# A change to a kernel

A Trainium2 kernel in raw Bass. Each change is traced through the code before it is run; then its result is given, and at the end why.

## The inputs

From the reference program:

~~~python
D_MODEL = 1024
BATCH = 1
SEQ = 256
DEPTH = 1
MIX_WIDTH = D_MODEL
MLA_WIDTH = MIX_WIDTH // 2
RET_WIDTH = MIX_WIDTH - MLA_WIDTH
MLA_HEADS = 4
MLA_NOPE_DIM = 128
MLA_ROPE_DIM = 64
MLA_QK_DIM = MLA_NOPE_DIM + MLA_ROPE_DIM
MLA_V_DIM = MLA_WIDTH // MLA_HEADS
MLA_Q_RANK = 256
MLA_KV_RANK = 128
Q_BLOCK = 128
RET_HEADS = 4
RET_HEAD_DIM = RET_WIDTH // RET_HEADS
RET_CHUNK = 128
MEM_TOKENS = 256
CROSS_HEADS = 4
CROSS_HEAD_DIM = D_MODEL // CROSS_HEADS
N_GROUPS = 4
EXPERTS_PER_GROUP = 8
N_EXPERTS = N_GROUPS * EXPERTS_PER_GROUP
TOP_K = 2
EXPERT_FF = 256
ROPE_BASE = 10000.0
EPS = 1e-6
NEG_INF = -1e30
IN_SPLITS = (MLA_Q_RANK, MLA_KV_RANK, MLA_ROPE_DIM, RET_WIDTH, RET_WIDTH, RET_WIDTH, RET_WIDTH)
IN_COLS = sum(IN_SPLITS)
D_RNN = D_MODEL
RG_HEADS = 4
RG_BLOCK = D_RNN // RG_HEADS
RG_C = 8.0
CONV4_WIDTH = 4
D_CONV = D_MODEL
CONV3_WIDTH = 3
D_FF = ((8 * D_MODEL + 3 * 256 - 1) // (3 * 256)) * 256
PLE_DIM = 256
W_IN = sum(IN_SPLITS_2)
def setup_inputs(seed=0):
    out = dict(first_inputs(seed))
    for name, value in second_inputs(seed + 1).items():
        if name != "x":
            out[name + "_2"] = value
    return out
def setup_inputs(seed=0):
    import zlib
    import numpy as np
    out = dict(_drawn_inputs(seed))
    spreads = {}
    factors = {'mla_q_norm_g': 7.698,
     'mla_kv_norm_g': 8.0,
     'mla_q_qk_g': 8.0,
     'mla_k_qk_g': 8.0,
     'ret_gn_g': 12.741,
     'cross_norm_g': 8.0,
     'mem_norm_g': 4.609,
     'cross_q_qk_g': 4.7,
     'cross_k_qk_g': 5.085,
     'b_rg_r_2': 200.0,
     'b_rg_i_2': 200.0,
     'g_ple_2': 200.0,
     'moe_norm_g': 8.0,
     'router_b_group': 8.0,
     'router_b_expert': 8.0,
     'g_mix_2': 8.0,
     'conv4_b_2': 64.0,
     'w_rg_r_2': 64.0,
     'w_rg_i_2': 38.0,
     'lru_lambda_2': 50.064,
     'g_ffn_2': 47.667,
     'p_2': 8.0,
     'conv4_w_2': 8.0,
     'w_ple_gate_2': 8.0,
     'w_ple_2': 8.0}
    for name, (base, spread) in spreads.items():
        noise = np.random.default_rng([zlib.crc32(name.encode()), seed]).standard_normal(out[name].shape)
        drawn = base * np.exp(spread * noise) if base else spread * noise
        out[name] = __import__('jax').numpy.asarray(drawn.astype(out[name].dtype))
    for name, factor in factors.items():
        out[name] = (out[name] * factor).astype(out[name].dtype)
    return out
~~~

## The kernel

This version passes the check below. Parts that the changes do not touch are left out, as marked.

~~~python
from contextlib import ExitStack
import numpy as np
import concourse.bass as bass
from concourse import mybir
F32 = mybir.dt.float32
F32R = mybir.dt.float32r
I32 = mybir.dt.int32
ALU = mybir.AluOpType
ACT = mybir.ActivationFunctionType
AX = mybir.AxisListType.X
P = 128
D = 1024
T = 2
KD = D // P
# ... lines 15 to 20 left out
GROUPS, PER_GROUP = 4, 8
EXPERTS = GROUPS * PER_GROUP
# ... lines 23 to 25 left out
STRIP = 32
QUAD = P // STRIP
QUADS = EXPERTS // QUAD
QUAD_UNITS = 3 * QUAD
CHOICES = EXPERTS + GROUPS
# ... lines 31 to 35 left out
def constants():
# ... lines 37 to 46 left out
    inv = [np.float32(10000.0) ** (-np.arange(n, dtype=np.float32) / np.float32(n)) for n in (ROPE // 2, RET // 2)]
    inv = np.broadcast_to(np.concatenate(inv), (P, 96))
    first = np.broadcast_to(np.arange(PER_GROUP, 0, -1), (P, PER_GROUP))
    earlier = np.triu(np.ones((P, P)), 1) + OWN * np.eye(P)
    slots = np.broadcast_to(OWN + np.arange(STRIP), (P, STRIP))
    return np.concatenate([ident, first, slots, earlier, mask, decay, inv], 1).astype(np.float32)
MAGIC = 1.5 * 2.0 ** 23
PI_BELOW = 3.1415925
HEAD_LINKS = 15
OWN = 1024.0
KEPT_COLS = P + PER_GROUP + STRIP
SPENT_COLS = P + 2 * P + HEADS * 2 * P + 96
def two_pi_parts():
    left, parts = 2 * np.pi, []
    for _ in range(3):
        unit = 2.0 ** (np.floor(np.log2(left)) - 7)
        parts.append(float(np.floor(left / unit) * unit))
        left -= parts[-1]
    return parts + [float(np.float32(left))]
def build(nc, a, out):
    with ExitStack() as ctx:
        program(nc, a, out, ctx)
def program(nc, a, out, ctx):
    def sb(name, shape, dt=F32):
        return ctx.enter_context(nc.sbuf_tensor(name, shape, dt))
    sems = {}
    def sem(name):
        if name not in sems:
            sems[name] = ctx.enter_context(nc.semaphore(name))
        return sems[name]
    bank = [ctx.enter_context(nc.psum_tensor(f"bank{b}", [P, 512], F32)) for b in range(8)]
    def parts(*tensors):
        memory = ExitStack()
        made = [memory.enter_context(nc.sbuf_tensor(name, shape, dt)) for name, shape, dt in tensors]
        return memory, made
    stage = sb("stage", [P, RING, SLOT])
    split_memory, (w_hi, w_lo) = parts(("w_hi", [P, RING, SLOT], F32R), ("w_lo", [P, RING, SLOT], F32R))
    split_memory.close()
    whole = sb("whole", [P, 2 * RING, SLOT])
# ... lines 86 to 102 stand in the diff
    spent_memory.close()
    spent_unit = sb("spent_unit", [P, SLOT])
    earlier, mask = spent[:, 0:P], spent[:, P:3 * P]
    decay = spent[:, 3 * P:11 * P].rearrange("p (h q) -> p h q", h=HEADS)
    inv_freq = spent[:, 11 * P:]
    norm_g = sb("norm_g", [P, 7, KD])
    ret_g = sb("ret_g", [P, HEADS])
    MEM_G, ATTN_G, CROSS_G, MOE_G, MIX_G, FFN_G, PLE_G, RET_G = range(8)
    def gain_of(gain, k):
        return ret_g[:, k - HEADS:k - HEADS + 1] if gain == RET_G else norm_g[:, gain, k:k + 1]
    gather_g = sb("gather_g", [P, KD])
    qn_g = sb("qn_g", [P, 2])
    kvn_g = sb("kvn_g", [P, 1])
    nope_g = sb("nope_g", [P, 2])
    rope_g = sb("rope_g", [P, 2, ROPE])
    cqk_g = sb("cqk_g", [P, 2, 2])
    r_bias = sb("r_bias", [P, CHOICES])
    r_w = sb("r_w", [P, KD, CHOICES])
    pos_i = sb("pos_i", [P, T], I32)
    pos_f = sb("pos_f", [P, T])
    vec = sb("vec", [P, VEC_ROWS])
    conv4_w = vec[:, 0:4 * KD]
    conv3_w = vec[:, 4 * KD:7 * KD]
    conv4_b, half_br, half_bi, lam = (vec[:, (7 + n) * KD:(8 + n) * KD] for n in range(4))
    softplus2 = sb("softplus2", [P, KD])
    sums, inverse, rstd, half_rstd = (sb(n, [P, T]) for n in ("sums", "inverse", "rstd", "half_rstd"))
    ffn_scale = sb("ffn_scale", [P, T])
    result_sums = sb("result_sums", [P, T, 2])
    end_sums = sb("end_sums", [P, 2])
    q_scale = sb("q_scale", [P, T * HEADS])
    head_sums, head_inv, head_rstd = (sb(n, [P, 16]) for n in ("head_sums", "head_inv", "head_rstd"))
    lat_sums, lat_inv, lat_rstd = (sb(n, [P, 4]) for n in ("lat_sums", "lat_inv", "lat_rstd"))
    gn_stats = sb("gn_stats", [P, T * HEADS, 6])
    gn_mv = sb("gn_mv", [P, T * HEADS, 2])
    gn_inv, gn_rstd = sb("gn_inv", [P, T * HEADS]), sb("gn_rstd", [P, T * HEADS])
    top, neg_top, exp_sum, exp_inv = (sb(n, [P, 2 * T * HEADS]) for n in ("top", "neg_top", "exp_sum", "exp_inv"))
    lam_t = sb("lam_t", [P, 6, KD])
# ... lines 140 to 145 stand in the diff
    silu_t = sb("silu_t", [P, T, FF])
    silu_g = sb("silu_g", [P, T, FF])
    token_now = sb("token_now", [P, T, P], F32R)
    hiddenT = sb("hiddenT", [P, 2, P])
    gain_in, mem_gain_in = hidden[0:6 * KD + HEADS, 0, 0:P], silu_g[0:KD, 0, 0:P]
    def over_both(v):
        return v.unsqueeze(1).to_broadcast([P, 2, 256])
    def by_feature(v):
        return v.rearrange("p (f t) -> p f t", f=2)
    attention_memory = ExitStack()
    arena_words = 16896 + 384
    arena = attention_memory.enter_context(nc.sbuf_tensor("arena", [P, arena_words], F32))
    taken = [0]
    def part(words):
        at = taken[0]
        taken[0] += words
        assert taken[0] <= arena_words, taken[0]
        return arena[:, at:at + words]
    k_crossT = part(KD * 256).rearrange("p (j t) -> p j t", j=KD)
    v_cross = part(T * D).rearrange("p (t n) -> p t n", t=T)
    share1 = part(T * D)
    k_cross = share1.rearrange("p (t n) -> p t n", t=T)
    q_mla = share1[:, 0:T * 768].rearrange("p (t h d) -> p t h d", t=T, h=HEADS)
    scores = share1[:, 0:1536]
    q_cross = share1.rearrange("p (t n) -> p t n", t=T)
    share2 = part(2048)
    k_mla = share2[:, 0:1536].rearrange("p (t h d) -> p t h d", t=T, h=HEADS)
    probsT = share2[:, 0:1536].rearrange("p (h s) -> p h s", h=HEADS)
    v_mla = part(T * 512).rearrange("p (t h d) -> p t h d", t=T, h=HEADS)
    latent = part(T * 448).rearrange("p (t n) -> p t n", t=T)
    r_q = part(T * 512)
    r_k = part(T * 512)
    r_v = part(T * 512).rearrange("p (t n) -> p t n", t=T)
    r_gate = r_q.rearrange("p (t n) -> p t n", t=T)
    r_s0 = r_q.rearrange("p (h q) -> p h q", h=HEADS)
    r_s1 = r_k[:, 0:512].rearrange("p (h q) -> p h q", h=HEADS)
    rot_q, rot_k = (xs[:, t] for t in range(T))
    turned = part(4096)
    angle = turned[:, 3072:3072 + 4 * T * 96].rearrange("p (s n) -> p s n", s=4)
    r_qT, r_kT = (turned[:, n * 1024:(n + 1) * 1024].rearrange("p (h t) -> p h t", h=HEADS) for n in (0, 1))
    qT_n, qT_r, kT_n, kT_r = (turned[:, n * 1024:(n + 1) * 1024].rearrange("p (h t) -> p h t", h=HEADS) for n in range(4))
    kT_r = kT_r[:, 0:2]
    def by_pairs(v):
        return v.rearrange("p (n o) t -> p n o t", o=2)
    q_crossT = turned[:, 0:2048].rearrange("p (j t) -> p j t", j=KD)
    c_scores = share1.rearrange("p (t h m) -> p t h m", t=T, h=HEADS)
    c_probsT = share2.rearrange("p (t h m) -> p t h m", t=T, h=HEADS)
    qk_r = [xs[:, :, 256 * w:256 * w + 256].rearrange("p t (h d) -> p t h d", h=HEADS) for w in (0, 1)]
    attention_memory.close()
    embed = sb("embed", [P, T, D])
    recurrent_memory = ExitStack()
    def rb(name, shape, dt=F32):
        return recurrent_memory.enter_context(nc.sbuf_tensor(name, shape, dt))
    xpad = rb("xpad", [P, 2, 259])
    cpad = rb("cpad", [P, 2, 258])
    y_sq, y_in, y_tanh, c_in, q_inv, decay_a, u_in, states, gr_tanh, gc_tanh, merged = (
        rb(n, [P, 512]) for n in ("y_sq", "y_in", "y_tanh", "c_in", "q_inv", "decay_a", "u_in", "states", "gr_tanh",
                                  "gc_tanh", "merged"))
    rx, conv3, r_tanh, tau, i_tanh, root_tau = (
        rb(n, [P, 2, 256]) for n in ("rx", "conv3", "r_tanh", "tau", "i_tanh", "root_tau"))
    rx_hi, rx_lo = rb("rx_hi", [P, 512], F32R), rb("rx_lo", [P, 512], F32R)
    hT_hi, hT_lo = rb("hT_hi", [P, KD, 2 * P], F32R), rb("hT_lo", [P, KD, 2 * P], F32R)
    row_wide, scale_row, scale_row2 = rb("row_wide", [P, T, P])[:], rb("scale_row", [P, 256])[:], rb("scale_row2", [P, 256])[:]
    recurrent_memory.close()
    expert_memory = ExitStack()
    def eb(name, shape, dt=F32):
        return expert_memory.enter_context(nc.sbuf_tensor(name, shape, dt))
    over_values, over_scores = (eb(n, [P, SLOT])[:] for n in ("over_values", "over_scores"))
    raw_turned = eb("raw_turned", [P, KD, T * P])
# ... lines 215 to 231 stand in the diff
    def by_part(c, t):
        return kept[:, t, :, 64 * c:64 * c + 64].rearrange("p k q -> p q k")
    ple_gate = sb("ple_gate", [P, T, D])
    fin_g = sb("fin_g", [P, D])
    def columns(w, c0, n, h):
        return w.rearrange("(k p) n -> p k n", k=KD)[:, 4 * h:4 * h + 4, c0:c0 + n], 4 * n
    w_in, w_kv = a["w_in"][0], a["cross_w_kv"][0]
    before = []
    for c in range(4):
        before += [columns(w_kv, 512 * c, 512, h) for h in range(2)]
    U_LAT = len(before)
    before += [columns(w_in, 0, 448, h) for h in range(2)]
    U_RQ = len(before)
    for c in range(3):
        before += [columns(w_in, 448 + 512 * c, 512, h) for h in range(2)]
    U_RK, U_RV, U_UQ = U_RQ + 2, U_RQ + 4, U_RQ + 6
    before.append((a["mla_w_uq"][0].rearrange("(p k) n -> p (k n)", k=2), 1536))
    before.append((a["mla_w_ukv"][0], 1024))
    U_UKV, U_RG = U_UQ + 1, U_UQ + 2
    before += [columns(w_in, 448 + 512 * 3, 512, h) for h in range(2)]
    U_OUT = len(before)
    U_CQ, U_CO = U_OUT + 4, U_OUT + 8
    for w, halves_of in (("w_out", (1, 0)), ("cross_w_q", (0, 1)), ("cross_w_o", (0, 1))):
        for h in halves_of:
            before += [columns(a[w][0], 512 * c, 512, h) for c in range(2)]
    U_MOE = len(before)
    U_HEADS = U_MOE
    HEAD_GROUPS = (0, 1, 3, 4, None, 2, None, 5, 6)
    RX, GELU, C_CONV, X_CONV, RG_R, B_CONV, RG_I, G_R, G_C = range(9)
    UNITS_HEAD = len(HEAD_GROUPS)
    U_OUT2 = U_HEADS + UNITS_HEAD * HEADS
    U_FFN = U_OUT2 + 4
    FFN_BASE = U_FFN
    U_GATE = FFN_BASE + 3 * STEPS_FFN
    U_END = U_GATE + 4
    middle = []
    for h in range(2):
        for c in range(2):
            middle.append((a["w_out_2"][0].rearrange("(k p) n -> p k n", k=KD)[:, 4 * h:4 * h + 4, 512 * c:512 * c + 512], 2048))
# ... lines 271 to 410 left out
    def strip(j):
        return slice(STRIP * j, STRIP * j + STRIP)
# ... lines 413 to 424 left out
    for name in products:
        name, b = name if isinstance(name, tuple) else (name, 4 + (b + 1) % 4)
        where[name] = b, sum(at == b for at, _ in where.values())
# ... lines 428 to 453 left out
    small_loads += [
# ... lines 455 to 463 left out
        (r_bias[:, EXPERTS:], a["router_b_group"].to_broadcast([P, GROUPS])),
        (r_bias[:, 0:EXPERTS], a["router_b_expert"].to_broadcast([P, EXPERTS])),
        (r_w[:, :, EXPERTS:], a["router_w_group"][0].rearrange("(k p) n -> p k n", k=KD)),
        (r_w[:, :, 0:EXPERTS], a["router_w_expert"][0].rearrange("(k p) n -> p k n", k=KD)),
# ... lines 468 to 498 left out
    def turned_rows(name):
        return (hT_hi, hT_lo) if name == "mix" else (xT_hi, xT_lo)
    def high_ready(eng, name, n):
        eng.wait_ge(sem("xT_hi"), 4 * TURNED.index(name) + nth(TURN_ORDER.get(name, range(4)), n))
# ... lines 503 to 517 left out
    def routing(dve, then):
        tt, ts, stt = nc.vector.tensor_tensor, nc.vector.tensor_scalar, nc.vector.scalar_tensor_tensor
# ... lines 520 to 534 left out
            return v.unsqueeze(2).to_broadcast([P, rows, PER_GROUP])
        def by_token(v):
            return v.rearrange("p (t o) -> p t o", t=T)
        equal, hot1, weights, hot1_mine = (field(n) for n in range(4))
        best, best_logit, best_mine = small(0), small(1), small(2, T)
        group_sum, expert_sum, group_weight = small(3, T), small(4, T), small(5, T)
        group_hot = by_group(hot1)[:, :, GROUPS, 0:GROUPS]
        my_group = group_hot.unsqueeze(3).to_broadcast([P, T, GROUPS, PER_GROUP])
        marks = by_group(chosen[:])
        row_weight = first_weight.unsqueeze(1).to_broadcast([P, rows, PER_GROUP])
        def largest(dst, src):
            return nc.vector.tensor_reduce(dst, src, AX, ALU.max)
        def choose():
            score = flat_of(biased)
            for t in range(T):
                ins = stt(biased[:, t, 0:CHOICES], product(dve, f"router{t}")[:, 0:CHOICES], rstd[:, t:t + 1], r_bias[:], ALU.mult, ALU.add)
            ins.then_inc(sem("biased_ready"), 1)
            dve.wait_ge(sem("biased_ready"), 1)
            then(largest(best, by_row(score)))
            then(tt(by_row(equal), by_row(score), across(best), ALU.is_equal))
            then(tt(by_row(equal), by_row(equal), row_weight, ALU.mult))
            then(largest(best, by_row(equal)))
            then(tt(by_row(hot1), by_row(equal), across(best), ALU.is_equal))
            then(stt(score, hot1, -3e38, score, ALU.mult, ALU.add))
            ins = largest(best, by_row(score))
            tt(experts_of(weights), first_weight.unsqueeze(1).unsqueeze(1).to_broadcast([P, T, GROUPS, PER_GROUP]), my_group, ALU.mult)
            then(ins)
            ins = tt(by_row(equal), by_row(score), across(best), ALU.is_equal)
            tt(experts_of(hot1_mine), experts_of(hot1), my_group, ALU.mult)
            then(ins)
            then(tt(experts_of(equal), experts_of(equal), experts_of(weights), ALU.mult))
            rows_of = equal.rearrange("p (t e) -> p t e", t=T)[:, :, 0:EXPERTS]
            then(largest(best_mine, rows_of))
            then(tt(rows_of, rows_of, by_token(best_mine).to_broadcast([P, T, EXPERTS]), ALU.is_equal))
            tt(marks, experts_of(equal), experts_of(hot1_mine), ALU.add).then_inc(sem("experts_chosen"), 1)
        def differences():
            for t in range(T):
                been_read(dve, f"router{t}")
            then(largest(best_logit, by_row(flat_of(logits))))
            tt(by_row(flat_of(diffs)), by_row(flat_of(logits)), across(best_logit), ALU.subtract).then_inc(sem("route_diffs"), 1)
# ... lines 575 to 581 stand in the diff
        def fill_slots(q, ranks=hot_rank):
            tt(by_slots(slot_of[:]), slot_numbers.unsqueeze(1).unsqueeze(1).to_broadcast([P, T, QUAD, STRIP]),
               ranks[:, :, QUAD * q:QUAD * q + QUAD].unsqueeze(3).to_broadcast([P, T, QUAD, STRIP]), ALU.is_equal)\
                .then_inc(sem("slots_filled"), 1)
        def scale_gates():
            dve.wait_ge(sem("norm_half"), nth(NORMS, "moe"))
            then(tt(gate_scale[:], half_rstd[:], rstd[:], ALU.mult))
        def weigh():
            dve.wait_ge(sem("route_exps"), 1)
            ge, ee = exps[:, :, EXPERTS:CHOICES], exps[:, :, 0:EXPERTS]
            chosen_exps = weights[:, 0:T * EXPERTS].rearrange("p (t e) -> p t e", t=T)
            group_exps = equal[:, 0:T * GROUPS].rearrange("p (t g) -> p t g", t=T)
            nc.vector.tensor_reduce(group_sum, ge, AX, ALU.add)
            tt(group_exps, ge, group_hot, ALU.mult)
            then(tt(chosen_exps, ee, chosen[:].bitcast(F32).rearrange("p (t e) -> p t e", t=T), ALU.mult))
            nc.vector.tensor_reduce(group_weight, group_exps, AX, ALU.add)
            then(nc.vector.tensor_reduce(expert_sum, chosen_exps, AX, ALU.add))
            then(tt(group_sum, group_sum, expert_sum, ALU.mult))
            then(nc.vector.reciprocal(group_sum, group_sum))
            then(tt(group_sum, group_sum, group_weight, ALU.mult))
            then(tt(group_sum, group_sum, gate_scale[:], ALU.mult))
            nc.vector.tensor_copy(token_gates[:, :, :, 1], half_rstd[:].unsqueeze(2).to_broadcast([P, T, EXPERTS])).then_inc(sem("token_gates"), 1)
            tt(token_gates[:, :, :, 0], chosen_exps, by_token(group_sum).to_broadcast([P, T, EXPERTS]), ALU.mult).then_inc(sem("token_gates"), 1)
        def count_overflow():
            been_read(dve, "rank")
            then(ts(counts[:], counts[:], STRIP + 0.5, None, ALU.is_gt))
            then(nc.vector.tensor_reduce(over_n[:, 0:1], counts[:], AX, ALU.max))
            nc.vector.tensor_copy(over_i[:, 0:1], over_n[:, 0:1]).then_inc(sem("over_known"), 1)
        return choose, differences, first_slots, keep_counts, fill_slots, scale_gates, weigh, count_overflow
    END_FIRST, END_SECOND = slice(512, 768), slice(768, D)
    def store(eng, t, at):
        eng.dma_start(out[0].rearrange("(t p) d -> p t d", p=P)[:, t, at], embed[:, t, at]).then_inc(sem("stored"), 16)
    block = ctx.enter_context(nc.Block())
    @block.sync
    def _(sp):
        def memory(c):
            at = slice(512 * c, 512 * c + 512)
            sp.dma_start(xs[:, :, at], a["mem"][0].rearrange("(t p) d -> p t d", p=P)[:, :, at]).then_inc(sem(f"mem_loaded{c}"), 16)
        def first_unit(k, n, landed):
            sp.dma_start(stage[:, 0, 512 * k:512 * (k + n)].rearrange("p (k n) -> p k n", k=n), before[0][0][:, k:k + n])\
# ... lines 622 to 629 left out
        def load_last_downs(c, landed):
            for i in range(QUADS * QUAD_UNITS - QUAD, QUADS * QUAD_UNITS):
                unit_read(sp, before_in_place(i))
                src = experts_w[2][i % QUAD + EXPERTS - QUAD]
# ... lines 634 to 645 left out
                sp.wait_ge(sem("x_attn"), 1)
# ... lines 647 to 701 left out
        with sp.If(over_flag > 0):
            sp.wait_ge(sem("over_started"), 1)
            with sp.Fori(0, EXPERTS) as e:
# ... lines 705 to 714 left out
        for n, unit in enumerate(middle):
            load_unit(sp, *unit, U_OUT2 + n)
# ... lines 717 to 720 left out
        for n, unit in enumerate(last):
            load_unit(sp, *unit, U_GATE + n)
# ... lines 723 to 727 left out
    def _(pool):
# ... lines 729 to 742 left out
    def _(act):
# ... lines 744 to 772 left out
        def high_parts(name, gain, pairs=range(4)):
            for n in pairs:
# ... lines 775 to 782 left out
                ins.then_inc(sem("xT_hi"), 1)
# ... lines 784 to 881 left out
        for k in range(2):
            ins = copy_half(act, "cq", k, cT_hi[:, k], qn_g[:, k:k + 1])
        ins.then_inc(sem("cT_hi"), 1)
        copy_half(act, "ckv", 0, cT_hi[:, 2], kvn_g[:, 0:1]).then_inc(sem("cT_hi"), 1)
# ... lines 886 to 1046 left out
        nc.scalar.activation(exps[:], diffs[:], ACT.Exp).then_inc(sem("route_exps"), 1)
        def swiglu(name, base, steps, scale_of):
# ... lines 1049 to 1052 left out
            def high(e, to=aT_hi):
# ... lines 1054 to 1068 left out
            high(steps - 1, cT_hi)
# ... lines 1070 to 1098 left out
        with act.If(over_flag > 0):
            with act.Fori(0, EXPERTS) as e:
# ... lines 1101 to 1105 left out
            act.wait_ge(sem("over_started"), EXPERTS + 1)
# ... lines 1107 to 1114 left out
        def mix_high(n):
# ... lines 1116 to 1119 left out
            ins.then_inc(sem("xT_hi"), 1)
# ... lines 1121 to 1141 left out
        with act.Fori(0, HEADS) as h:
            def unit(j):
                split_hi(act, 512 if j in (RG_R, RG_I) else SLOT, U_HEADS + j, UNITS_HEAD, h)
# ... lines 1145 to 1148 left out
            unit(X_CONV)
            act.wait_ge(sem("conv4_done"), h + 1)
            nc.scalar.activation(rx_hi[:], rx[:].rearrange("p f t -> p (f t)"), ACT.Copy).then_inc(sem("rx_hi"), 1)
            unit(RG_R)
            unit(B_CONV)
# ... lines 1154 to 1159 left out
            unit(RG_I)
# ... lines 1161 to 1164 left out
            unit(G_R)
# ... lines 1166 to 1172 left out
            unit(G_C)
            done(RG_I)
# ... lines 1175 to 1187 left out
            nc.scalar.activation(flat3(xT_hi[:])[:, bass.ds(h * 512, 512)], merged[:], ACT.Copy, scale=0.5).then_inc(sem("merged_hi"), 1)
# ... lines 1189 to 1232 left out
        nc.scalar.activation(last, last, ACT.Copy, scale=inverse[:, 1:2]).then_inc(sem("result_half"), 1)
# ... lines 1234 to 1236 left out
    def _(dve):
# ... lines 1238 to 1247 left out
        tt, ts, stt = nc.vector.tensor_tensor, nc.vector.tensor_scalar, nc.vector.scalar_tensor_tensor
# ... lines 1249 to 1252 left out
        def low_half(name, j, lo, hi, gain):
            b = bank[where[name][0]]
            return stt(lo, b[:, 256 * j:256 * j + 256], gain, hi.bitcast(F32), ALU.mult, ALU.subtract)
# ... lines 1256 to 1323 left out
        for piece in two_pi_parts():
            then(stt(angle[:, 0], angle[:, 3], -piece, angle[:, 0], ALU.mult, ALU.add))
# ... lines 1326 to 1347 left out
        dve.wait_ge(sem("cT_hi"), 1)
        for k in range(2):
            ins = low_half("cq", k, cT_lo[:, k], cT_hi[:, k], qn_g[:, k:k + 1])
        frees(ins, "cq")
        dve.wait_ge(sem("cT_hi"), 2)
        frees(low_half("ckv", 0, cT_lo[:, 2], cT_hi[:, 2], kvn_g[:, 0:1]), "ckv")
# ... lines 1354 to 1411 left out
        for t in range(T):
            dve.wait_ge(sem("rg_tanh"), t + 1)
            ins = stt(r_gate[:, t], r_gate[:, t], 1.0, pair(C_RG)[t][:, :], ALU.add, ALU.mult)
# ... lines 1415 to 1419 left out
            stt(xs[:, t, 512:1024], xs[:, t, 512:1024], half_rstd[:, t:t + 1], r_gate[:, t], ALU.mult, ALU.mult)\
                .then_inc(sem("cat_scaled"), 1)
        def masked(n):
# ... lines 1423 to 1429 left out
            stt(neg_top[:, at:at + heads], top[:, at:at + heads], -1.0, q_scale[:, at:at + heads], ALU.mult, ALU.mult)\
# ... lines 1431 to 1470 left out
        def cross_top(p, t):
# ... lines 1472 to 1474 left out
            stt(neg_top[:, m:m + 2], top[:, m:m + 2], -1.0, q_scale[:, m:m + 2], ALU.mult, ALU.mult).then_inc(sem("cross_top"), 1)
# ... lines 1476 to 1531 left out
        for n in range(8, 0, -1):
            then(stt(s, s, 1.0 / (2 * n + 1), w, ALU.add, ALU.mult))
        then(stt(s, s, 1.0, z, ALU.add, ALU.mult))
        then(ts(softplus2[:], lam, -1.0, 0.0, ALU.mult, ALU.max))
        then(stt(softplus2[:], s, 2.0, softplus2[:], ALU.mult, ALU.add))
# ... lines 1537 to 1542 left out
        for v in (biased, logits):
# ... lines 1544 to 1565 left out
        stt(inverse[:, 1:2], sums[:, 1:2], 1.0 / D, inverse[:, 1:2], ALU.mult, ALU.add).then_inc(sem("norm_sums"), 1)
# ... lines 1567 to 1583 left out
        dve.wait_ge(sem("token_gates"), 2)
        gather_scaled(0)
        count_overflow()
        def swiglu(name, base, steps, gate_of):
            def hiddens(e):
                for t in range(T):
                    dve.wait_ge(sem(name + "_tanh"), e * 2 + (t + 1))
                    stt(silu_g[:, t], silu_t[:, t], 1.0, columns_bank(e, t)[:, 0:FF], ALU.add, ALU.mult).then_inc(sem(name + "_silu"), 1)
                for t in range(T):
                    dve.wait_ge(sem(name + "_silu"), e * 2 + (t + 1))
                    stt(hidden[:, t], columns_bank(e, t)[:, FF:2 * FF], gate_of(t, e), silu_g[:, t], ALU.mult, ALU.mult)\
                        .then_inc(sem(name + "_hidden"), 1)
            def low(e, to=aT_lo, hi=aT_hi):
                dve.wait_ge(sem(name + "_aT_hi"), e + 1)
                tt(flat3(to[:, 0:2]), bank[6][:, :], flat3(hi[:, 0:2]).bitcast(F32), ALU.subtract).then_inc(sem(name + "_aT_lo"), 1)
            def step(i, first=False):
                if not first:
                    split_lo(dve, SLOT, base + 4, 3, i - 1)
                split_lo(dve, SLOT, base + 2, 3, i)
                hiddens(i)
                split_lo(dve, SLOT, base + 3, 3, i)
                low(i)
            step(0, first=True)
            with dve.Fori(1, steps - 1) as i:
                step(i)
            split_lo(dve, SLOT, base + 1 + 3 * (steps - 1))
            hiddens(steps - 1)
            split_lo(dve, SLOT, base + 3 * steps - 1)
            low(steps - 1, cT_lo, cT_hi)
            split_lo(dve, SLOT, U_GATE)
        def add_down(c, signal):
            for n in (2 * c, 2 * c + 1):
                dst = x[:, n % 2, 512 * (n // 2):512 * (n // 2) + 512]
                tt(dst, dst, bank[n][:, :], ALU.add).then_inc(sem(signal), 1)
        def expert_quad(q):
            if q < QUADS - 1:
                dve.wait_ge(sem("slots_turned"), q + 1)
                fill_slots(q + 1)
            dve.wait_ge(sem("expert_tanh"), q + 1)
            stt(silu_g[:, 0], silu_t[:, 0], 1.0, bank[6][:, 0:FF], ALU.add, ALU.mult).then_inc(sem("expert_silu"), 1)
            dve.wait_ge(sem("expert_silu"), q + 1)
            stt(hidden[:, 0], bank[6][:, FF:2 * FF], slot_gates[:, q, 0:1], silu_g[:, 0], ALU.mult, ALU.mult).then_inc(sem("expert_hidden"), 1)
            if q < QUADS - 1:
                gather_scaled(q + 1)
                for c in range(2):
                    down_low(q, c)
        def down_low(q, c):
            dve.wait_ge(sem("expert_y_hi"), 2 * q + c + 1)
            tt(y_lo[:, c], bank[4 + c][:, :], y_hi[:, c].bitcast(F32), ALU.subtract).then_inc(sem("expert_y_lo"), 1)
        def copy_sum(c):
            dve.wait_ge(sem("expert_returned"), 2 * c + 2)
            nc.vector.tensor_copy(x[:, 1, 512 * c:512 * c + 512], bank[2 * c + 1][:, :]).then_inc(sem("sums_copied"), 1)
        for q in range(QUADS - 1):
            if q == QUADS - 2:
# ... lines 1638 to 1644 stand in the diff
            ins.then_inc(sem("over_rows"), 1)
            dve.wait_ge(sem("over_rows"), 1)
            with dve.Fori(0, EXPERTS) as e:
                for t in range(T):
                    dve.wait_ge(sem("over_tanh"), e * 2 + (t + 1))
                    stt(silu_g[:, t], silu_t[:, t], 1.0, bank[4 + t][:, 0:FF], ALU.add, ALU.mult).then_inc(sem("over_silu"), 1)
                for t in range(T):
                    dve.wait_ge(sem("over_silu"), e * 2 + (t + 1))
                    stt(hidden[:, t], bank[4 + t][:, FF:2 * FF], left_gates[:, t, bass.ds(e, 1)], silu_g[:, t], ALU.mult, ALU.mult)\
                        .then_inc(sem("over_hidden"), 1)
            dve.wait_ge(sem("over_started"), EXPERTS + 1)
        copy_sum(0)
        copy_sum(1)
        expert_quad(QUADS - 1)
        def mix_low(n):
            high_ready(dve, "mix", n)
            for j in range(2):
                k = 2 * n + j
                ins = stt(hT_lo[:, k], bank[n][:, 256 * j:256 * j + 256], gain_of(MIX_G, k), hT_hi[:, k].bitcast(F32), ALU.mult, ALU.subtract)
            ins.then_inc(sem("mix_low"), 1)
        def add_rows(c):
            for t in range(T):
                dve.wait_ge(sem("rows_returned"), 2 * c + t + 1)
                dst = x[:, t, 512 * c:512 * c + 512]
                tt(dst, dst, bank[6 + t][:, :], ALU.add).then_inc(sem("x_moe"), 1)
        def first_columns_lo(f):
            s = U_HEADS % RING
            dve.wait_ge(hi_ready if f else main.half_ready, U_HEADS + 1)
            tt(of_columns(w_lo[:, s], f), of_columns(stage[:, s], f), of_columns(w_hi[:, s], f).bitcast(F32), ALU.subtract)\
                .then_inc(lo_ready if f else sem("first_columns"), 1)
        down_low(QUADS - 1, 0)
        mix_low(0)
        mix_low(1)
        add_rows(0)
        down_low(QUADS - 1, 1)
        first_columns_lo(0)
        mix_low(2)
        mix_low(3)
        first_columns_lo(1)
# ... lines 1684 to 1692 left out
        then(nc.vector.memset(cpad[:, :, 0:2], 0.0))
        split_lo(dve, SLOT, U_HEADS + C_CONV)
        b = product(dve, "scales")
        then(nc.vector.tensor_copy(scale_row, b[:, 0:256]))
        ins = tt(scale_row2, scale_row, scale_row, ALU.mult)
        frees(ins, "scales")
        been_read(dve, "scales")
        with dve.Fori(0, HEADS) as h:
            links = [0]
            def link(ins):
                links[0] += 1
                ins.then_inc(sem("head_chain"), 1)
                dve.wait_ge(sem("head_chain"), h * HEAD_LINKS + links[0])
            def unit(j):
                split_lo(dve, 512 if j in (RG_R, RG_I) else SLOT, U_HEADS + j, UNITS_HEAD, h)
            def done(j):
                dve.wait_ge(unit_done, h * UNITS_HEAD + (U_HEADS + j + 1))
            def col(v, tap, f):
                return v[:, bass.ds(h * 2 + (tap * KD + f), 1)]
            def scaled(dst, src, row):
                return tt(by_feature(dst[:]), by_feature(src[:, :]), over_both(row), ALU.mult)
            done(RX)
            tt(xpad[:, :, 3:259], by_feature(bank[0][:, :]), over_both(scale_row), ALU.mult).then_inc(sem("rx_copied"), 1)
            dve.wait_ge(sem("rx_copied"), h + 1)
            unit(X_CONV)
            for f in range(2):
                ins = ts(rx[:, f], xpad[:, f, 0:256], col(conv4_w, 0, f), col(conv4_b, 0, f), ALU.mult, ALU.add)
            for tap in range(1, 4):
                link(ins)
                for f in range(2):
                    ins = stt(rx[:, f], xpad[:, f, tap:tap + 256], col(conv4_w, tap, f), rx[:, f], ALU.mult, ALU.add)
            ins.then_inc(sem("conv4_done"), 1)
            dve.wait_ge(sem("rx_hi"), h + 1)
            tt(rx_lo[:], rx[:].rearrange("p f t -> p (f t)"), rx_hi[:].bitcast(F32), ALU.subtract).then_inc(sem("rx_lo"), 1)
            done(GELU)
            scaled(y_in, bank[1], scale_row).then_inc(sem("y_scaled"), 1)
            unit(RG_R)
            unit(B_CONV)
            dve.wait_ge(sem("y_squared"), h + 1)
# ... lines 1732 to 1750 stand in the diff
            split_lo(dve, SLOT, U_HEADS + 9, UNITS_HEAD, h)
            done(G_R)
            scaled(gr_tanh, bank[5], scale_row).then_inc(sem("gates_scaled"), 1)
            done(B_CONV)
            y_conv = conv3[:].rearrange("p f t -> p (f t)")
            link(tt(y_conv, bank[4][:, :], y_conv, ALU.mult))
            tt(conv3[:], conv3[:], over_both(scale_row), ALU.mult)
            dve.wait_ge(sem("i_tanh"), h * 2 + 2)
            stt(u_in[:], i_tanh[:].rearrange("p f t -> p (f t)"), 1.0, rx[:].rearrange("p f t -> p (f t)"), ALU.add, ALU.mult)
            dve.wait_ge(sem("root_tau"), h + 1)
            link(tt(q_inv[:], root_tau[:].rearrange("p f t -> p (f t)"), q_inv[:], ALU.mult))
            link(tt(u_in[:], u_in[:], q_inv[:], ALU.mult))
            for f in range(2):
                ins = nc.vector.tensor_tensor_scan(states[:, 256 * f:256 * f + 256], decay_a[:, 256 * f:256 * f + 256],
                                                   u_in[:, 256 * f:256 * f + 256], 0.0, ALU.mult, ALU.add)
            link(ins)
            link(tt(y_in[:], y_in[:], states[:], ALU.mult))
            dve.wait_ge(sem("gr_tanh"), h + 1)
            stt(y_in[:], gr_tanh[:], 1.0, y_in[:], ALU.add, ALU.mult)
            done(G_C)
            scaled(gc_tanh, bank[6], scale_row).then_inc(sem("gates_scaled"), 1)
            split_lo(dve, SLOT, U_HEADS + 10, UNITS_HEAD, h)
            dve.wait_ge(sem("gc_tanh"), h + 1)
            link(stt(y_conv, gc_tanh[:], 1.0, y_conv, ALU.add, ALU.mult))
            stt(merged[:], y_in[:], 0.5, y_conv, ALU.mult, ALU.add).then_inc(sem("merged"), 1)
            split_lo(dve, SLOT, U_HEADS + 11, UNITS_HEAD, h)
            dve.wait_ge(sem("merged_hi"), h + 1)
            stt(flat3(xT_lo[:])[:, bass.ds(h * 512, 512)], merged[:], 0.5,
                flat3(xT_hi[:])[:, bass.ds(h * 512, 512)].bitcast(F32), ALU.mult, ALU.subtract).then_inc(sem("merged_lo"), 1)
            assert links[0] == HEAD_LINKS, links[0]
        split[0] = U_OUT2 + 3
        splits_to(U_FFN + 1)
        add_chunk(0, C_OUT2, U_OUT2 + 2, "x_rnn")
        splits_to(U_FFN + 2)
        low_parts("ffn", FFN_G, (0, 1))
        add_chunk(1, C_OUT2, U_OUT2 + 3, "x_rnn")
        stats(x, ple_gate, [("x_rnn", 2)], "ffn")
        low_parts("ffn", FFN_G, (2, 3))
        halves("ffn")
# ... lines 1790 to 1806 left out
        def gated(n, t, at):
            dve.wait_ge(sem("ple_tanh"), n)
            g, e, dst = (v[:, t, at] for v in (ple_gate, embed, x))
            then(stt(g, g, 1.0, e, ALU.add, ALU.mult))
            stt(dst, g, 0.5, dst, ALU.mult, ALU.add).then_inc(sem("x_ple"), 1)
# ... lines 1812 to 1817 left out
        def result(t, at, by):
            return stt(embed[:, t, at], x[:, t, at], by, fin_g[:, at], ALU.mult, ALU.mult)
# ... lines 1820 to 1848 left out
    def _(pe):
# ... lines 1850 to 1867 left out
        def half_unit(u, c, h, xt):
# ... lines 1869 to 1871 left out
            for k in range(2):
                for t, o in enumerate(outs):
                    mm(o, xT_hi[:, at_k(xt, 4 * h + k), P * t:P * t + P], w_hi[:, s, 512 * k:512 * k + 512],
                       start=first_half(xt, h) and k == 0, stop=False)
            been_read(pe, f"{xt}{2 * h}")
            for k in range(2):
                lows(outs, xT_lo, at_k(xt, 4 * h + k), w_hi[:, s, 512 * k:512 * k + 512])
            first_lo_ready(pe, u)
            for k in range(2):
                for t, o in enumerate(outs):
                    mm(o, xT_hi[:, at_k(xt, 4 * h + k), P * t:P * t + P], w_lo[:, s, 512 * k:512 * k + 512],
# ... lines 1883 to 1908 left out
        def first_unit(u):
            outs = [pair(C_K)[t][:, :] for t in range(T)]
            for k in range(4):
# ... lines 1912 to 1916 left out
                for t, o in enumerate(outs):
                    mm(o, xT_hi[:, kk, P * t:P * t + P], w_hi[at], start=kk == 0, stop=False)
                def low_weights():
                    pe.wait_ge(lo_ready if k == 3 else sem("first_lo"), u + 1 if k == 3 else 3 * u + k + 1)
                    for t, o in enumerate(outs):
                        ins = mm(o, xT_hi[:, kk, P * t:P * t + P], w_lo[at], start=False, stop=kk == KD - 1)
# ... lines 1923 to 1927 left out
                lows(outs, xT_lo, kk, w_hi[at])
# ... lines 1929 to 1933 left out
        def wide(c, u, cols=512, xt=None, th=xT_hi, tl=xT_lo, free=True):
# ... lines 1935 to 1974 left out
        def unread(n):
            for _ in range(n):
# ... lines 1977 to 1991 left out
        for c in range(4):
# ... lines 1993 to 1997 left out
            else:
                chunk_free(C_K + c)
                wide_unit(2 * c, C_K + c, 0, 512, xT_hi, xT_lo, "mem")
                wide_unit(2 * c + 1, C_K + c, 1, 512, xT_hi, xT_lo, "mem",
# ... lines 2002 to 2006 left out
        wide_unit(U_LAT, C_LAT, 0, 448, xT_hi, xT_lo, "attn", last=lambda: turn("attn", x, [], (2, 3)))
        wide_unit(U_LAT + 1, C_LAT, 1, 448, xT_hi, xT_lo, "attn")
# ... lines 2009 to 2025 left out
        for c in range(2):
            chunk_free(C_UQ + c)
            for k in range(2):
                for t in range(T):
                    at = 768 * k + 384 * c
                    ins = three(pair(C_UQ + c)[t][:, 0:384], cT_hi[:, k, P * t:P * t + P], cT_lo[:, k, P * t:P * t + P],
# ... lines 2032 to 2039 left out
        for c in range(2):
            chunk_free(C_UKV + c)
            for t in range(T):
                ins = three(pair(C_UKV + c)[t][:, :], cT_hi[:, 2, P * t:P * t + P], cT_lo[:, 2, P * t:P * t + P],
# ... lines 2044 to 2059 left out
        wide_unit(U_RG, C_RG, 0, 512, xT_hi, xT_lo, last=lambda: turn_tiles("qn", lambda h, t: q_mla[:, t, h, 0:NOPE]))
# ... lines 2061 to 2073 left out
        wide_unit(U_RG + 1, C_RG, 1, 512, xT_hi, xT_lo,
# ... lines 2075 to 2094 left out
        wide_unit(U_OUT, C_OUT, 1, 512, xT_hi, xT_lo, "cat", by_halves=True)
# ... lines 2096 to 2113 left out
        wide_unit(U_OUT + 1, C_OUT + 1, 1, 512, xT_hi, xT_lo, "cat", before={2: turn_probs_self, 3: self_values}, by_halves=True)
        wide_unit(U_OUT + 2, C_OUT, 0, 512, xT_hi, xT_lo, "cat", by_halves=True)
        wide_unit(U_OUT + 3, C_OUT + 1, 0, 512, xT_hi, xT_lo, "cat",
                  last=lambda: turn("crossq", x, [("x_attn", 1)], (0, 1)))
        wide_unit(U_CQ, C_CQ, 0, 512, xT_hi, xT_lo, "crossq",
                  last=lambda: turn("crossq", x, [("x_attn", 2)], (2, 3)))
        wide_unit(U_CQ + 1, C_CQ + 1, 0, 512, xT_hi, xT_lo, "crossq")
        wide_unit(U_CQ + 2, C_CQ, 1, 512, xT_hi, xT_lo, "crossq")
# ... lines 2122 to 2140 left out
        wide_unit(U_CQ + 3, C_CQ + 1, 1, 512, xT_hi, xT_lo, "crossq", before={2: lambda: turn_queries(0)})
# ... lines 2142 to 2198 left out
        wide_unit(U_CO, C_CO, 0, 512, xT_hi, xT_lo, "catc", before={3: turn_embed})
        pieces = ((0, pair(C_CO + 1)[0], slice(0, 512)), (1, pair(C_CO + 1)[1], slice(0, 256)), (1, bank[where["right"][0]], slice(256, 512)))
        def last_columns(u, n, before={}):
            s = u % RING
            t, b, at = pieces[n]
            for k in range(4):
# ... lines 2205 to 2209 left out
                ins = three(b[:, 0:at.stop - at.start], xT_hi[:, kk, P * t:P * t + P], xT_lo[:, kk, P * t:P * t + P],
# ... lines 2211 to 2218 left out
        wide_unit(U_CO + 2, C_CO, 1, 512, xT_hi, xT_lo, "catc")
# ... lines 2220 to 2254 left out
        def waiting(n):
            for _ in range(n):
# ... lines 2257 to 2267 left out
        mm(b[:, 0:T * EXPERTS], before_it[:], chosen[:], start=True, stop=False)
        fills(mm(b[:, EXPERTS:T * EXPERTS], ones[:], chosen[:, 0:EXPERTS], start=False, stop=True), "rank")
        for t in range(T):
            ins = mm(bank[3][:, 0:EXPERTS], ones[:], chosen[:, EXPERTS * t:EXPERTS * t + EXPERTS], start=t == 0, stop=t == T - 1)
# ... lines 2272 to 2293 left out
        def turn_slots(q):
            if q == 0:
                pe.wait_ge(sem("token_gates"), 2)
                been_read(pe, "rank")
            for j in range(QUAD):
                for t in range(T):
                    mm(bank[7][strip(j), 0:2], slot_of[:, t, strip(j)], token_gates[:, t, QUAD * q + j], start=t == 0, stop=t == T - 1)
# ... lines 2301 to 2361 left out
                pe.wait_ge(sem("ple_loaded"), 16)
# ... lines 2363 to 2390 left out
        def overflow_experts():
# ... lines 2392 to 2399 left out
            with pe.Fori(0, EXPERTS) as e:
# ... lines 2401 to 2441 left out
        def swiglu(name, base, steps):
            def columns_of(half, u0, per, i, before={}):
                pe.wait_ge(lo_ready, count(u0 + 1, per, i))
                s = u0 % RING
                for k in range(4):
# ... lines 2447 to 2449 left out
                    if per == 0 and kk % 2 == 0:
                        outs, at = [columns_bank(i, t)[:, :] for t in range(T)], slice(512 * k, 512 * k + 512)
                        high_ready(pe, name, kk // 2)
                        highs(outs, xT_hi, kk, w_hi[:, s, at], w_lo[:, s, at], kk == 0)
                        been_read(pe, f"{name}{kk // 2}")
                        ins = lows(outs, xT_lo, kk, w_hi[:, s, at])
                        continue
                    for t in range(T):
                        ins = three(columns_bank(i, t)[:, :], xT_hi[:, kk, P * t:P * t + P], xT_lo[:, kk, P * t:P * t + P],
# ... lines 2459 to 2461 left out
            def down(e, u0, per, i, first=False, last_step=False, between=None):
# ... lines 2463 to 2465 left out
                th, tl = (cT_hi, cT_lo) if last_step else (aT_hi, aT_lo)
# ... lines 2467 to 2511 left out
        def head(h, first=False):
# ... lines 2513 to 2564 left out
            block_diagonal(RG_I, 0)
            features(G_R, 5)
# ... lines 2567 to 2570 left out
        for half in range(2):
            pe.wait_ge(sem("merged_lo"), 2 * half + 2)
            for c in range(2):
                wide_unit(U_OUT2 + 2 * half + c, C_OUT2 + c, half, 512, xT_hi, xT_lo,
                          last=(lambda: turn("ffn", x, [("x_rnn", 1)], (0, 1))) if half and c else None)
        swiglu("ffn", FFN_BASE, STEPS_FFN)
        wide_unit(U_GATE, C_GATE, 0, 512, xT_hi, xT_lo, "ple", last=lambda: turn("ple", x, [("x_ffn", 4)], (2, 3)))
        def gate_tile(o, t, c, half, first=0):
            u = U_GATE + 2 * half + c
            pe.wait_ge(lo_ready, u + 1)
            for k in range(4):
                kk, at = 4 * half + k, 512 * k + first
                ins = three(o, xT_hi[:, kk, P * t:P * t + P], xT_lo[:, kk, P * t:P * t + P],
# ... lines 2584 to 2618 left out
~~~

## The check

Each version is built for the chip and then run in the instruction-level simulator with its race detector on. The run must end, and the outputs must be finite and agree with the reference within bounds. A version can fail by a data race, a semaphore race, a deadlock, NaN or inf, wrong values, a read of memory that it has not written, or a refusal by the build. The simulator fills memory that was never written with NaN and refuses most reads of bytes that still belong to an earlier tile.

## Change 1, to the kernel above

~~~diff
--- before.py
+++ after.py
@@ -86,17 +86,19 @@
     x = sb("x", [P, T, D])
     ones, before_it = (sb(n, [P, P], F32R) for n in ("ones", "before_it"))
     xs = sb("xs", [P, T, D])
-    turned_memory, (xT_hi, xT_lo, aT_hi, aT_lo, cT_hi, cT_lo) = parts(
-        ("xT_hi", [P, KD, 2 * P], F32R), ("xT_lo", [P, KD, 2 * P], F32R), ("aT_hi", [P, 2, 2 * P], F32R),
+    turned_memory, (_, xT_hi, xT_lo, aT_hi, aT_lo, cT_hi, cT_lo) = parts(
+        ("turned_apart", [P, 16], F32), ("xT_hi", [P, KD, 2 * P], F32R), ("xT_lo", [P, KD, 2 * P], F32R), ("aT_hi", [P, 2, 2 * P], F32R),
         ("aT_lo", [P, 2, 2 * P], F32R), ("cT_hi", [P, 3, 2 * P], F32R), ("cT_lo", [P, 3, 2 * P], F32R))
     turned_memory.close()
     return_memory, (rows_unit,) = parts(("rows_unit", [P, SLOT], F32))
     return_memory.close()
     y_hi, y_lo = sb("y_hi", [P, 2, 512], F32R), sb("y_lo", [P, 2, 512], F32R)
     turned_unit = sb("turned_unit", [P, SLOT])
+    sb("turned_end", [P, 32])
     ple_w = sb("ple_w", [P, SLOT])
     p_turned = sb("p_turned", [P, 2, 2 * P])
     const = sb("const", [P, KEPT_COLS])
+    sb("spent_apart", [P, 24])
     ident = const[:, 0:P]
     first_weight, slot_numbers = const[:, P:P + PER_GROUP], const[:, P + PER_GROUP:]
     spent_memory, (spent, trig, vec_in) = parts(("spent", [P, SPENT_COLS], F32), ("trig", [P, 2, T, 96], F32), ("vec_in", [VEC_ROWS, P], F32))
@@ -140,6 +142,7 @@
     decay_rate = lam_t[:, 5]
     one_col, warm = sb("one_col", [P, 1]), sb("warm", [P, 1])
     over_n, over_i = sb("over_n", [P, 2]), sb("over_i", [P, 2], I32)
+    sb("hidden_apart", [P, 24])
     hidden_memory, (hidden_unit,) = parts(("hidden_unit", [P, SLOT], F32))
     hidden_memory.close()
     hidden = sb("hidden", [P, T, FF])
@@ -215,17 +218,16 @@
     over_latent = [eb(f"over_latent{n}", [P, SLOT])[:] for n in range(2)]
     logits, biased, diffs, exps = (eb(n, [P, T, FIELDS * PER_GROUP]) for n in ("logits", "biased", "diffs", "exps"))
     chosen = eb("chosen", [P, T * EXPERTS], F32R)
-    hot_rank = eb("hot_rank", [P, T, EXPERTS])
+    hot_rank, left_gates = biased[:, :, 0:EXPERTS], exps[:, :, 0:EXPERTS]
     counts = eb("counts", [P, EXPERTS])
     slot_of = eb("slot_of", [P, T, P])
     slot_gates = eb("slot_gates", [P, QUADS, 2])
-    left_gates = eb("left_gates", [P, T, EXPERTS])
     x_sums, gate_scale = eb("x_sums", [P, T, 2]), eb("gate_scale", [P, T])
-    eb("unused2", [P, 74])
+    token_gates = eb("token_gates", [P, T, EXPERTS, 2])
+    eb("unused2", [P, 58])
     over_queries, over_turned = (eb(n, [P, SLOT])[:] for n in ("over_queries", "over_turned"))
     xg = eb("xg", [P, KD, P])
     route = xg[:].rearrange("p k s -> p (k s)")[:, 0:9 * T * EXPERTS].rearrange("p (a n) -> p a n", a=9)
-    token_gates = eb("token_gates", [P, T, EXPERTS, 2])
     expert_memory.close()
     p_in = hidden
     kept = xs[:].rearrange("p t (k q) -> p t k q", k=KD)
@@ -575,7 +577,7 @@
         def first_slots():
             ranks = product(dve, "rank")[:, 0:T * EXPERTS].rearrange("p (t e) -> p t e", t=T)
             fill_slots(0, ranks)
-            nc.vector.tensor_copy(hot_rank[:], ranks)
+            nc.vector.tensor_copy(hot_rank, ranks)
         def keep_counts():
             dve.wait_ge(sem("experts_counted"), 1)
             frees(nc.vector.tensor_copy(counts[:], bank[3][:, 0:EXPERTS]), "rank")
@@ -1638,7 +1640,7 @@
                 over_flag = overflow(dve)
             expert_quad(q)
         with dve.If(over_flag > 0):
-            stt(left_gates[:], hot_rank[:], OWN + STRIP - 0.5, token_gates[:, :, :, 0], ALU.is_gt, ALU.mult)
+            stt(left_gates, hot_rank, OWN + STRIP - 0.5, token_gates[:, :, :, 0], ALU.is_gt, ALU.mult)
             dve.wait_ge(sem("over_blocks"), KD)
             for k in range(KD):
                 ins = ts(over_rows[:, k], bank[4 + k // 2][:, 256 * (k % 2):256 * (k % 2) + 256], gather_g[:, k:k + 1], None, ALU.mult)
@@ -1732,19 +1734,19 @@
             stt(y_sq[:], y_sq[:], 1.0, y_in[:], ALU.add, ALU.mult).then_inc(sem("gelu_inner"), 1)
             dve.wait_ge(sem("gelu_tanh"), h + 1)
             link(stt(y_in[:], y_tanh[:], 1.0, y_in[:], ALU.add, ALU.mult))
+            unit(RG_I)
             dve.wait_ge(sem("c_copied"), h + 1)
             done(X_CONV)
             link(tt(cpad[:, :, 2:258], by_feature(bank[3][:, :]), by_feature(c_in[:]), ALU.mult))
             link(tt(cpad[:, :, 2:258], cpad[:, :, 2:258], over_both(scale_row2), ALU.mult))
             for f in range(2):
                 ins = ts(conv3[:, f], cpad[:, f, 0:256], col(conv3_w, 0, f), None, ALU.mult)
+            unit(G_R)
             for tap in range(1, 3):
                 link(ins)
                 for f in range(2):
                     ins = stt(conv3[:, f], cpad[:, f, tap:tap + 256], col(conv3_w, tap, f), conv3[:, f], ALU.mult, ALU.add)
             link(ins)
-            unit(RG_I)
-            unit(G_R)
             unit(G_C)
             dve.wait_ge(sem("tau"), h * 2 + 2)
             ts(q_inv[:], decay_a[:], 0.5, 0.5, ALU.mult, ALU.add)
~~~

### Trace

1. Hunks in order.
 - Hunk 1: 16 words ahead of `xT_hi` inside the closed `parts` stack, 32 after `turned_unit`, 24 after `const`.
 - Hunk 2: 24 words before `hidden_unit`/`hidden`.
 - Hunk 3: `hot_rank` becomes a view of `biased`, `left_gates` a view of `exps`; `token_gates` moves from the end of expert memory to after `gate_scale`; `unused2` goes from 74 to 58 words.
 - Hunks 4, 5: `[:]` dropped from the two views.
 - Hunk 6: in the DVE head loop, `unit(RG_I)` moves before the X_CONV wait and `unit(G_R)` before the tap loop.

2. Space. Persistent growth is 32 + 24 + 24 = 80 words. Expert memory loses `hot_rank` (64), `left_gates` (64) and 16 words of `unused2`, and `token_gates` only moves. The peak lies in expert memory: about 16,240 words, against about 15,626 in recurrent memory and a 17,280-word arena that starts 2,048 words lower. The peak falls by 64 words, so space is no concern.

3. Turned block, in words from its base, taking SLOT as 2048 (`middle` units are 2048 wide). Before, `xT_hi` was 0-2048 and `xT_lo` 2048-4096, with `y_hi`/`y_lo` and `turned_unit` lying exactly over them. Now `xT_hi` is 16-2064, `xT_lo` 2064-4112, `aT_hi` from 4112, `cT_hi` 5136-5904, `cT_lo` 5904-6672. The overlays are `turned_unit` 2048-4096, `turned_end` to 4128, `ple_w` 4128-6176, `p_turned` to 6688. Nothing reaches `const` at 6688.

4. Does `turned_unit` now destroy live `xT_hi` data? It covers `xT_hi` words 2032-2047: block 7, tokens 240-255. The load wait of that unit is left out. In the printed consumers the low part of a block is read last: `highs(...)` and then `lows(outs, xT_lo, kk, ...)`, and `xT_lo` is itself made from `xT_hi`. The TensorE page says matmuls start and complete in program order, so a wait that protects `xT_lo` block 7 after such a product also covers `xT_hi`. In the other direction, the next printed writer is `flat3(xT_hi[:])[:, bass.ds(h * 512, 512)]` at h = 3, after all expert quads. This stays the one shared strip whose guard is not fully printed.

5. `ple_w` and `p_turned`: `cT_lo` words 256-271 pass from `p_turned` to `ple_w`. `ple_w` already covered all of `cT_hi`, including part 2, which U_UKV reads after the cq product. A load that waits for that read also follows the cq reads of `cT_lo`. `aT` is first written in the ffn.

6. The `spent` and `hidden` pads precede whole overlay groups (`spent`/`spent_unit`, `hidden_unit`/`hidden`), so relative overlaps are unchanged and only addresses move.

7. `hot_rank` in `biased`. The last printed read of `biased` is the second `tt(by_row(equal), by_row(score), across(best), ALU.is_equal)` in `choose`. The writer is `nc.vector.tensor_copy(hot_rank, ranks)`, after `product(dve, "rank")`, whose PE operand `chosen` exists only after `experts_chosen`. Both are DVE. The view is [P, 2, 32] with row step 40, and `ranks[:, :, QUAD * q:QUAD * q + QUAD].unsqueeze(3)` slices it as before. The pad fill at `for v in (biased, logits)` comes earlier in the stream.

8. `left_gates` in `exps`. ACT writes `exps` once (`route_exps`), and `weigh` reads it on DVE behind that wait. The overflow branch writes `stt(left_gates, ...)` much later on DVE; its inputs are `biased` and `token_gates`, not `exps`. `left_gates[:, t, bass.ds(e, 1)]` is a dynamic slice of a view, the form used for `flat3(xT_hi[:])`. All are fp32 SBUF operands starting at partition 0.

9. `token_gates` at its new place. FIELDS is 5, from `by_group(hot1)[:, :, GROUPS, 0:GROUPS]`. `exps` ends at 10560, `chosen` at 10624, `counts` 10656, `slot_of` 10912, `slot_gates` 10928, and `token_gates` begins near 10934. Recurrent `hT_hi` begins near 10762, so `token_gates` now lies under `hT_hi` blocks 0 and 1. Can `mix_high(0)` overwrite it while PE still reads? The last PE read is `turn_slots(7)`, which feeds `slot_gates[:, 7]`, read by `hidden` in `expert_quad(QUADS - 1)`. `slot_gates` lay under block 0 before as well, so the order that protects it protects this earlier read. The overflow read on DVE precedes that `hidden` in program order.

10. `unused2`. Unrounded, the old offset of `over_queries` is 11136, exactly the start of `turned` (arena 13184 less 2048), and the new one is 11120. That would put `over_turned` over the last 16 words of `q_crossT`, and `over_queries` over the end of `r_v`. Is that real? It depends on whether the allocator rounds each tensor. With 32-byte rounding, `x_sums` takes 8 words, `gate_scale` 8, and `unused2` 64 now against 80 before. The new start is then 10928 + 16 + 128 + 64 = 11136, and the old one was 11152.

11. Evidence for rounding. Rounded to 8 words, the tensors from `norm_g` to `over_i` sum to 1032 (with VEC_ROWS 88). With the spent offset 32 + 168 + 24 = 224 and the new 24, that gives 1280, a multiple of 128. Unrounded, the sum is 911, and the pads would align nothing. The pads fit 32-byte rounding, under which the new layout puts `over_queries` and `over_turned` exactly on the two halves of `turned`. Step 10's overlap is therefore unlikely, though the printed text does not state the rule.

12. Head loop. `unit(RG_I)` calls `split_lo`, which needs ACT's high part and a free `w_lo` slot; RG_I is unit 6, G_R is 7. Before it, DVE has already issued `rx_lo`, RG_R, B_CONV and both gelu steps. The moves skip only `c_copied`, `done(X_CONV)`, the `cpad` products and the taps. `cpad` and `conv3` have printed consumers only on DVE, so nothing ACT must finish first is seen to wait for them. The slot waits go to older units, and `rx_hi`/`rx_lo` are already sent. Could PE need bank 3 read first? RG_I goes to bank 0 and G_R to bank 5. No cycle appears.

13. `ins` is kept across `unit(G_R)`, and `link(ins)` then adds the increment to the earlier `ts`. The wait still comes after it, before the taps read `conv3`. The order RG_I, G_R, G_C is kept, so `lo_ready` counts match, and the number of links stays 15.

14. Weighing. No certain fault is found. The riskiest new access is the load of `turned_unit` over the tail of `xT_hi`, covered by `lows(outs, xT_lo, kk, ...)` being the later read; next is the 16-word question of step 10. `token_gates` under `hT_hi` is closed by the chain through `slot_gates`. The forecast is a pass; if that is wrong, a data race on one of those strips is the likeliest failure.

Verdict before the run: it passes the check (chance of passing: 75 in 100).

### Result

The version passed the check. It also gave the right result on a Trainium2 chip.

## Why change 1 passed

A near version failed with a data race:

~~~text
RaceCondition: Single-core race (core 0)
WRITE(xT_lo) without proper synchronization with prior op WRITE(ple_w) that updates ple_loaded to 16, but this WRITE only waited on ple_loaded >= 0. The prior op is SDMA packets on HWDGE queue of SP (qSPDynamicHW) engines 0,1,2,3,4,5,6,7,8,9,10,11,12,13,14,15 (#34 on engine 0).
Prior Instruction I-113 :  SP DMACopy wait:S[x_attn]>=1 out=[dt.float32@ple_w_set:[[2048, 128], [1, 2048]]] in=[dt.float32@in_w_ple_2_dram_set:[[2048, 128], [1, 2048]]] queue=qSPDynamicHW mode=Copy oob_is_err=True cce_op=AluOpType.bypass single_packet=False ant_dge_precooked=True  update:S[ple_loaded]+=16
[cut]
~~~

From that version to this one:

~~~diff
--- before.py
+++ after.py
@@ -95,9 +95,9 @@
     y_hi, y_lo = sb("y_hi", [P, 2, 512], F32R), sb("y_lo", [P, 2, 512], F32R)
     turned_unit = sb("turned_unit", [P, SLOT])
+    sb("turned_end", [P, 32])
     ple_w = sb("ple_w", [P, SLOT])
     p_turned = sb("p_turned", [P, 2, 2 * P])
-    sb("turned_end", [P, 16])
     const = sb("const", [P, KEPT_COLS])
-    sb("spent_apart", [P, 8])
+    sb("spent_apart", [P, 24])
     ident = const[:, 0:P]
     first_weight, slot_numbers = const[:, P:P + PER_GROUP], const[:, P + PER_GROUP:]
~~~

The place that could most easily have broken is the end of `xT_lo`. The added `turned_apart` moves `xT_hi` to words 16-2064 of the block and `xT_lo` to 2064-4112, while `turned_unit` still ends at 4096. `sb("turned_end", [P, 32])`, placed before `ple_w`, takes words 4096-4128, so `ple_w` starts at 4128, past the last word of `xT_lo`.

The near version had its 16-word `turned_end` after `p_turned`. There `ple_w` began at 4096 and lay over words 4096-4112, the last 16 words of block 7 of `xT_lo`. The message names that pair: I-113 loads `ple_w` after `S[x_attn]>=1`, and a write of `xT_lo` "only waited on ple_loaded >= 0". That write is likely a later low-part split on the Vector engine, such as the one for "crossq". In the kernel before the change `xT_lo` ended at 4096, exactly where `ple_w` began, so no order was needed.

The rule comes from the message: two writes to the same bytes need an order, and here the DMA's is its completion semaphore. The Trainium skill's DMA page says the same: data has landed only once the full increment has arrived. The other `spent_apart` size is not what the message speaks of. Harm from the near version on a chip: not run.

The trace in hindsight. Step 3 holds the deciding numbers: `xT_lo` to 4112, `ple_w` from 4128. It never draws the conclusion that `turned_end` is what keeps them apart, and step 14 ranks the tail of `xT_hi` as riskiest instead. So the pass was reached with the main risk only implied.

Step 4 is false in "the one shared strip whose guard is not fully printed": step 5's strip, `cT_lo` words 256-271 under `ple_w`, also rests on a load whose wait is left out ("A load that waits for that read"). The message shows that load waiting for `x_attn`. Step 4 is also false in "In the printed consumers the low part of a block is read last": the printed `half_unit` issues `lows(outs, xT_lo, ...)` and after it reads `xT_hi` again for the products with `w_lo`. Step 14's cover for the tail of `xT_hi` leans on the same claim, so the printed lines do not prove it.

Recounted, the other offsets hold: 6688, 11136, 1032. Steps 4 and 5 rest on left-out load waits and steps 10 and 11 on a guess at rounding; the pass agrees with that rounding without proving it.

To carry over. When a pad shifts one of two layouts that share memory, recompute both ends of every overlay, and check that a buffer loaded early by DMA still starts past the end of a neighbour that is written later without waiting for that load.
